# A change to a kernel

A Trainium2 kernel in raw Bass. Each change is traced through the code before it is run; then its result is given, and at the end why.

## The inputs

From the reference program:

~~~python
D_MODEL = 1024
BATCH = 1
SEQ = 128
DEPTH = 2
DEC_BATCH = 1
DEC_SEQ = 128
PAST_LEN = 128
GRID_W = 64
NORM_EPS = 1e-6
MLA_HEADS = 4
MLA_NOPE = 128
MLA_ROPE = 64
MLA_V = 128
Q_LORA = 384
KV_LORA = 256
ROPE_BASE = 10000.0
MLA_SCALE = (MLA_NOPE + MLA_ROPE) ** -0.5
Q_BLOCK = 128
GDN_HEADS = 4
GDN_DK = 64
GDN_DV = 64
GDN_CONV = 3
GDN_CHUNK = 64
RWKV_HEADS = 4
RWKV_N = 64
RWKV_W_LORA = 64
RWKV_A_LORA = 64
RWKV_G_LORA = 128
RWKV_GN_EPS = 64e-5
N_EXPERTS = 64
TOP_K = 8
N_GROUPS = 8
TOPK_GROUPS = 4
D_EXPERT = 256
D_SHARED = 256
ROUTE_SCALE = 2.5
MOE_BLOCK = 128
MLA_W = MLA_HEADS * MLA_V
GDN_QK = GDN_HEADS * GDN_DK
GDN_W = GDN_HEADS * GDN_DV
RWKV_W = RWKV_HEADS * RWKV_N
MIX_W = MLA_W + GDN_W + RWKV_W
GDN_CONV_CH = 2 * GDN_QK + GDN_W
P_MLA = Q_LORA + KV_LORA + MLA_ROPE
P_GDN = GDN_CONV_CH + GDN_W + 4 * GDN_HEADS
P_RWKV = 3 * RWKV_W + 2 * RWKV_W_LORA + 2 * RWKV_A_LORA + RWKV_G_LORA
P_IN = P_MLA + P_GDN + P_RWKV
~~~

The reference program's inputs, by name, type and shape:

~~~text
x_prompt: float32 [1, 128, 1024]
x_sample: float32 [1, 128, 1024]
cache_mla_ckv: float32 [1, 2, 128, 256]
cache_mla_kpe: float32 [1, 2, 128, 64]
state_gdn: float32 [1, 2, 2, 4, 64, 64]
state_rwkv: float32 [1, 2, 2, 4, 64, 64]
c: float32 [1, 1024]
c_ctx: float32 [1024]
ada_w: float32 [2, 1024, 6144]
ada_b: float32 [2, 6144]
norm1: float32 [2, 1024]
w_in: float32 [2, 1024, 2896]
mla_q_norm: float32 [2, 384]
mla_w_uq: float32 [2, 384, 768]
mla_kv_norm: float32 [2, 256]
mla_w_ukv: float32 [2, 256, 1024]
gdn_conv: float32 [2, 3, 768]
gdn_a_log: float32 [2, 2, 4]
gdn_dt_bias: float32 [2, 2, 4]
gdn_norm: float32 [2, 64]
rwkv_mu_prev: float32 [2, 1152]
rwkv_mu_next: float32 [2, 1152]
rwkv_w0: float32 [2, 2, 256]
rwkv_w2: float32 [2, 2, 64, 256]
rwkv_a0: float32 [2, 2, 256]
rwkv_a2: float32 [2, 2, 64, 256]
rwkv_g2: float32 [2, 128, 256]
rwkv_k_k: float32 [2, 256]
rwkv_k_a: float32 [2, 256]
rwkv_r_k: float32 [2, 4, 64]
rwkv_gn_w: float32 [2, 256]
rwkv_gn_b: float32 [2, 256]
w_out: float32 [2, 1024, 1024]
norm2: float32 [2, 1024]
moe_router: float32 [2, 1024, 64]
moe_bias: float32 [2, 64]
moe_w_gu: float32 [2, 64, 1024, 512]
moe_w_down: float32 [2, 64, 256, 1024]
shared_w_gu: float32 [2, 1024, 512]
shared_w_down: float32 [2, 256, 1024]
norm_f: float32 [1024]
~~~

## The kernel

This version passes the check below. Parts that the changes do not touch are left out, as marked.

~~~python
from contextlib import ExitStack
import numpy as np
import concourse.bass as bass
from concourse import mybir
F32 = mybir.dt.float32
I32 = mybir.dt.int32
BF16 = mybir.dt.bfloat16
U32 = mybir.dt.uint32
ALU = mybir.AluOpType
ACT = mybir.ActivationFunctionType
AX = mybir.AxisListType.X
T = 128
D = 1024
KD = D // 128
LAYERS = 2
EPS = 1e-6
HEADS = 4
NOPE, ROPE, VDIM = 128, 64, 128
# ... lines 19 to 34 left out
EXPERTS = 64
FF = 256
ROUTE_SCALE = 2.5
TOP_K = 8
BIG = 1e30
CAP = 64
PAIRS_MAIN = EXPERTS // 2
# ... lines 42 to 47 stand in the diff
SHIFTED = [Z_G + CONV * c for c in range(2)] + [Z_R + CONV * c for c in range(3)]
CONSTS = {}
CW = 0
for _n, _w in [("ident", 128), ("ones", 128), ("tri0", 128), ("tri1", 128), ("strict0", 128), ("strict1", 128),
               ("cen0", 128), ("cen1", 128), ("prev", 128), ("next", 128), ("half0", 1), ("half1", 1),
               ("cos", 64), ("sin", 64), ("before", 64), ("iota", 2 * T + CAP), ("index", 64)] + \
# ... lines 54 to 56 left out
def constants():
# ... lines 58 to 61 left out
    half = ROPE // 2
    inv = ROPE_BASE ** (-np.arange(0, half, 2) / half)
# ... lines 64 to 125 left out
class Tiles:
# ... lines 127 to 147 left out
    def emptied(self, l, name):
        return self.rank[l][name]
# ... lines 150 to 154 left out
PIECES = [pieces(l) for l in range(LAYERS)]
SLOTS = 4
# ... lines 157 to 166 left out
def ring_pieces(l, s):
    return ring_in_at(l, len(PIECES[l]) - SLOTS + s)
DOWN_LAYER = [16 * EXPERTS // SLOTS + 16 * PAIRS_MORE * (s < 2) + 16 * (s == 3) for s in range(SLOTS)]
def build(nc, a, consts, outs):
    tiles = Tiles()
    y_prompt, y_sample, new_ckv, new_kpe, new_gdn, new_rwkv = outs
    with ExitStack() as ctx:
        def sb(name, n, parts=128):
            return ctx.enter_context(nc.sbuf_tensor(name, [parts, n], F32))
        def sem(name):
            return ctx.enter_context(nc.semaphore(name))
        ring = [sb(f"ring{s}", 4096) for s in range(SLOTS)]
        W1 = sb("W1", 8192)
        PR = sb("PR", 7168)
# ... lines 181 to 183 left out
        Z = sb("z", 6144)
        GB = sb("gateB", 4096)
        SP = sb("small_params", 3088)
        SM = sb("small", 1624)
        most = ctx.enter_context(nc.sbuf_tensor("more_blocks", [128, 1 + 2 * MORE], I32))
        P = ctx.enter_context(nc.psum_tensor("P", [128, 8, 512], F32))
        def cst(name, parts=128):
            o, w = CONSTS[name]
            return C[0:parts, o:o + w]
        def many(ap, *dims):
            p, n = ap.shape
            return ap.rearrange("p (a n) -> p a n", a=1).to_broadcast([p, dims[0], n])
# ... lines 196 to 198 left out
        def v3(ap, k):
            return ap.rearrange("p (k n) -> p k n", k=k)
# ... lines 201 to 236 left out
        comb = sm["comb"].rearrange("p (g e) -> p g e", g=2)
# ... lines 238 to 271 left out
        for name, w in [("lw", 512), ("a", 512), ("kd", 512), ("Bf", 512), ("Kf", 512), ("R", 512), ("SA", 512),
                        ("gate", 256), ("kk", 256), ("w2", 512), ("a2", 512), ("g2", 256), ("wdT", 512),
                        ("oacc", 256)]:
            nat[name] = PR[:, o:o + w]
# ... lines 276 to 284 left out
        sq = nat["wdT"]
        oacc = nat["oacc"]
        sout = nat["a2"][0:64, :]
        down = [v3(W1[:, 2048 * s:2048 * s + 2048], 2) for s in range(SLOTS)]
        xe = [v3(PR[:, 1024 * i:1024 * i + 1024], KD) for i in range(2)]
# ... lines 290 to 308 stand in the diff
        xs = v3(PR[:, 2048:4096], 2)
        xs1 = v3(W1[:, 0:2048], 2)
        xo = v3(PR[:, 4096:6144], 2)
        normf = W1[:, 0:D]
        const_in = sem("const_in")
# ... lines 314 to 317 left out
        ring_in = [sem(f"ring_in{s}") for s in range(SLOTS)]
        down_in = [sem(f"down_in{s}") for s in range(SLOTS)]
        filled = sem("tile_filled")
        empty = {"V": sem("tile_emptied_v"), "A": sem("tile_emptied_a")}
# ... lines 322 to 360 left out
        ckv_out = sem("ckv_stored")
        state_ready = sem("state_ready")
        state_out = sem("state_stored")
        logit_v = sem("logits_copied")
# ... lines 365 to 370 stand in the diff
        sh_turn = sem("shared_act_turned")
        sh_ready = sem("shared_actT_ready")
        sh_y = sem("shared_y_full")
        cnt_ready = sem("counts_ready")
        oh_ready = sem("onehot_ready")
        xT_full = sem("xT_full")
        xT = {"A": sem("xT_ready_a"), "V": sem("xT_ready_v")}
        g_full = sem("gu_full")
        silu_e = sem("pair_silu")
        act_done = sem("pair_act")
        t_full = sem("act_turned")
        t_ready = sem("turned_ready")
        y_full = sem("y_full")
        y_out_e = {"A": sem("y_emptied_a"), "V": sem("y_emptied_v")}
        summed = sem("pairs_summed")
        own_step = sem("own_step")
# ... lines 387 to 389 left out
        narrow_turns = sem("narrow_turns")
        block = ctx.enter_context(nc.Block())
        @block.sync
        def _(sp):
            def chunk(ap):
                return ap.rearrange("a (k p) n -> p (a k) n", p=128)
            def pairs(ap):
                return ap.rearrange("a (p k) n -> p (a k) n", p=128)
# ... lines 398 to 401 left out
            for l in range(LAYERS):
                def piece(i, k, n, src):
                    if i >= SLOTS:
                        sp.wait_ge(filled, tiles.filled(l, last_tile(PIECES[l][i - SLOTS])))
                    dst = ring[i % SLOTS][:, 0:k * n]
                    if len(src.shape) == 3:
                        sp.dma_start(v3(dst, k), src).then_inc(ring_in[i % SLOTS], 16)
                    else:
                        dst = dst.rearrange("p (h k n) -> p h k n", h=2, k=k // 2)
                        for h in range(2):
                            sp.dma_start(dst[:, h, :, :], src[:, h, :, :]).then_inc(ring_in[i % SLOTS], 16)
# ... lines 413 to 420 stand in the diff
                        c = what[1]
                        piece(i, KD, ZW[c], blocks(a["w_in"][l:l + 1, :, 512 * c:512 * c + ZW[c]]))
                    elif what[0] == "w_out":
                        n = what[1]
                        piece(i, KD, 512, chunk(a["w_out"][l:l + 1, :, 512 * n:512 * n + 512]))
                    elif what == "uq":
                        piece(i, 3, 768, chunk(a["mla_w_uq"][l:l + 1, :, :]))
                    elif what == "ukv":
                        piece(i, 2, 1024, chunk(a["mla_w_ukv"][l:l + 1, :, :]))
                    elif what == "router":
                        piece(i, 2, 4 * EXPERTS, whole(a["moe_router"][l:l + 1, :, :]))
                    else:
                        piece(i, 2, 8 * FF, whole(a["shared_w_gu"][l:l + 1, :, :]))
                sp.wait_ge(mixed, l * 2 + 2)
                sp.wait_ge(state_out, l * 32 + 32)
                sp.dma_start(down[3], pairs(a["shared_w_down"][l:l + 1, :, :])).then_inc(down_in[3], 16)
                gu_all = a["moe_w_gu"].rearrange("l e k n -> (l e) k n")
                dn_all = a["moe_w_down"].rearrange("l e k n -> (l e) k n")
                base = l * PAIRS_LAYER
                def load_gu(s, e):
                    sp.dma_start(v3(ring[s][:, :], 2), whole(gu_all[bass.ds(e, 1), :, :])).then_inc(ring_in[s], 16)
                def load_down(s, e):
                    sp.dma_start(down[s], pairs(dn_all[bass.ds(e, 1), :, :])).then_inc(down_in[s], 16)
                def main_pair(p, u, first):
                    for i in range(2):
                        s = 2 * u + i
                        if first:
                            if s < 3:
                                sp.wait_ge(filled, tiles.filled(l, last_tile(PIECES[l][len(PIECES[l]) - SLOTS + s])))
                            else:
                                sp.wait_ge(sh_full, l * 2 + 2)
                        elif i == 0:
                            sp.wait_ge(g_full, base + p - 1)
                        sp.nop().then_inc(own_step, 1)
                        load_gu(s, l * EXPERTS + 2 * p + i)
                    for i in range(2):
                        s = 2 * u + i
                        if first and s == 3:
                            sp.wait_ge(sh_y, l + 1)
                        elif not first and i == 0:
                            sp.wait_ge(y_full, base + p - 1)
                        sp.nop().then_inc(own_step, 1)
                        load_down(s, l * EXPERTS + 2 * p + i)
                for u in range(2):
                    main_pair(u, u, True)
                with sp.Fori(1, PAIRS_MAIN // 2) as it:
                    for u in range(2):
                        main_pair(2 * it + u, u, False)
# ... lines 469 to 488 stand in the diff
            sp.dma_start(normf, a["norm_f"].rearrange("(a n) -> a n", a=1).partition_broadcast(128)
                         ).then_inc(normf_in, 16)
            for g, dst in enumerate((y_prompt, y_sample)):
                sp.wait_ge(y_ready, g + 1)
                sp.dma_start(dst[0], xo[:, g, :]).then_inc(y_out, 16)
            sp.wait_ge(y_out, 32)
            sp.wait_ge(ckv_out, 32 * LAYERS)
            sp.wait_ge(state_out, 32 * LAYERS)
        @block.tensor
        def _(pe):
            def tile(l, name):
                settled[0] = False
                i = tiles.index[l][name]
                assert i == order[0], name
# ... lines 503 to 506 left out
            def need(l, name):
                pe.wait_ge(empty[tiles.who[l][name]], tiles.emptied(l, name))
            def turn_narrow(out, src, unit):
                if not settled[0]:
                    pe.nop().then_inc(narrow_turns, 1)
# ... lines 512 to 516 left out
            cT = v3(sm["cT"], KD)
            for l in range(LAYERS):
                order[0] = 0
                pe.wait_ge(x_done, l + 1)
                def piece(i):
                    pe.wait_ge(ring_in[i % SLOTS], ring_in_at(l, i))
# ... lines 523 to 535 stand in the diff
                    b = tile(l, ("modT", la, j))
                    need(l, ("ada", la, j))
                    for k in range(4):
                        last = pe.transpose(b[:, 128 * k:128 * k + 128], stage.rearrange("r (p k) -> r k p", k=4)[:, k, :],
                                            ident)
                    last.then_inc(filled, 1)
                def gate(w, q, h):
                    b = tile(l, ("gate", w, q, h))
                    for k in range(4):
                        last = mm(b[:, 128 * k:128 * k + 128],
                                  modT[:, l, 2 + 3 * w, 4 * h + k, q:q + 1].to_broadcast([128, T]), ident, True, True)
# ... lines 547 to 577 left out
                for g in range(2):
# ... lines 579 to 581 left out
                    for c, c0 in enumerate(SHIFTED):
                        for s, shift in (("zp", "prev"), ("zn", "next")):
                            b = tile(l, (s, g, c))
                            mm(b[:, 0:CONV], cst(shift), z[:, g, c0:c0 + CONV], True, True).then_inc(filled, 1)
# ... lines 586 to 888 left out
                        bk = tile(l, ("rows", g, n))
# ... lines 890 to 893 left out
                bk = tile(l, ("pos",))
# ... lines 895 to 897 left out
                sh_banks = [n for n in range(8) if n != tiles.bank(l, ("pos",))]
                sums, xy, tb, gb = sh_banks[0:4], sh_banks[4:6], sh_banks[6], tiles.bank(l, ("pos",))
# ... lines 900 to 909 left out
                mm(bk[:, 128:192], cst("ones"), chosen[:, 1, :], False, True).then_inc(filled, 1)
                assert order[0] == len(tiles.order[l])
                pe.wait_ge(down_in[3], l * DOWN_LAYER[3] + 16)
                for g in range(2):
# ... lines 914 to 916 left out
                    for f in range(2):
                        last = pe.transpose(P[:, tb, 128 * f:128 * f + 128], act_[g][:, 128 * f:128 * f + 128], ident)
                    last.then_inc(sh_turn, 1)
                    pe.wait_ge(sh_ready, l * 2 + (g + 1))
                    for n in range(2):
                        for f in range(2):
                            last = pe.matmul(P[:, sums[2 * g + n], :], actT[g][:, f, :],
                                             down[3][:, f, 512 * n:512 * n + 512], start=f == 0, stop=f == 1,
                                             skip_group_check=True)
                last.then_inc(sh_y, 1)
                need(l, ("pos",))
                base = l * PAIRS_LAYER
                def gather(i, n, free=None):
                    pe.wait_ge(oh_ready, n + 1)
                    if free is not None:
                        for eng in "AV":
# ... lines 933 to 942 stand in the diff
                        pe.wait_ge(ring_in[s0 + s], loaded[s])
                    for eng in "AV":
                        pe.wait_ge(xT[eng], n + 1)
                    if free is not None:
                        pe.wait_ge(act_done, free)
                    pe.nop().then_inc(narrow_turns, 1)
                    for k in range(KD):
                        for s in range(2):
                            last = pe.matmul(P[64 * s:64 * s + 64, gb, :], xe[i][:, k, 64 * s:64 * s + 64],
                                             v3(ring[s0 + s][:, :], KD)[:, k, :], start=k == 0, stop=k == KD - 1,
                                             skip_group_check=True)
                    last.then_inc(g_full, 1)
                def turn(i, n, free=None):
                    pe.wait_ge(act_done, n + 1)
                    if free is not None:
                        pe.wait_ge(t_ready, free)
                    pe.nop().then_inc(narrow_turns, 1)
                    for f in range(2):
                        pe.transpose(P[:, tb, 128 * f:128 * f + 128], act_[i][:, 128 * f:128 * f + 128], ident)
                    for g in range(2):
                        last = pe.transpose(P[:, tb, 256 + 128 * g:384 + 128 * g], ow[i][:, g, :], ident)
                    last.then_inc(t_full, 1)
                def down_proj(i, n, s0, loaded, free=None):
                    for s in range(2):
                        pe.wait_ge(down_in[s0 + s], loaded[s])
                    pe.wait_ge(t_ready, n + 1)
                    if free is not None:
                        for eng in "AV":
                            pe.wait_ge(xT[eng], free)
                    pe.nop().then_inc(narrow_turns, 1)
                    for h in range(2):
                        for f in range(2):
                            for s in range(2):
                                last = pe.matmul(P[64 * s:64 * s + 64, xy[h], :], aeT[i][:, f, 64 * s:64 * s + 64],
                                                 down[s0 + s][:, f, 512 * h:512 * h + 512], start=f == 0, stop=f == 1,
                                                 skip_group_check=True)
                    last.then_inc(y_full, 1)
                def combine(i, n):
                    for eng in "AV":
                        pe.wait_ge(y_out_e[eng], n + 1)
                    pe.nop().then_inc(narrow_turns, 1)
                    for g in range(2):
                        for h in range(2):
                            last = pe.matmul(P[:, sums[2 * g + h], :], ohT[i][:, g, :],
                                             yo[i][:, 512 * h:512 * h + 512], start=False, stop=True,
                                             skip_group_check=True)
                    return last
                def main_pair(p, u, it, first=False, final=False):
                    n = base + p
                    s0 = 2 * u
                    gate_up(u, n, s0, [ring_pieces(l, s) + 16 * (it + 1) for s in (s0, s0 + 1)], None if first and u == 0 else n)
                    if not (final and u == 1):
                        gather(1 - u, n + 1, None if first and u == 0 else n)
                    turn(u, n, None if first and u == 0 else n)
                    if not (first and u == 0):
# ... lines 998 to 1003 stand in the diff
                with pe.Fori(1, PAIRS_MAIN // 2 - 1) as it:
                    for u in range(2):
                        main_pair(2 * it + u, u, it)
                for u in range(2):
                    main_pair(PAIRS_MAIN - 2 + u, u, PAIRS_MAIN // 2 - 1, final=True)
                combine(1, base + (PAIRS_MAIN - 1)).then_inc(summed, 1)
# ... lines 1010 to 1028 stand in the diff
                return ap[l:l + 1, :].partition_broadcast(128)
            def f(l, name):
                act.wait_ge(filled, tiles.filled(l, name))
                return P[:, tiles.bank(l, name), :]
            def done(ins, name):
                assert tiles.rank[now[0]][name] == cnt[0] + 1 and tiles.who[now[0]][name] == "A", name
                cnt[0] += 1
                ins.then_inc(empty["A"], 1)
            cnt, now = [0], [0]
            c16 = v3(sm["c16"], 2)
            for g, src in enumerate((a["c_ctx"].rearrange("(a n) -> a n", a=1), a["c"])):
                act.dma_start(c16[:, g, :], src.rearrange("a (p k) -> p (a k)", p=128)).then_inc(c_in, 16)
            act.dma_start(C[:, 0:128], consts[:, 0:128]).then_inc(ident_in, 16)
            for g, src in enumerate((a["x_prompt"], a["x_sample"])):
# ... lines 1043 to 1052 left out
            for l in range(LAYERS):
# ... lines 1054 to 1165 left out
                for pi, p in enumerate(PAIRS):
                    kind, g = p
                    if kind == "gdn":
# ... lines 1169 to 1172 left out
                        if g == 0:
                            act.wait_ge(gates_v, l * 4 + 4)
                            act.wait_ge(empty["V"], tiles.emptied(l, ("decay",)))
# ... lines 1176 to 1202 left out
                    else:
# ... lines 1204 to 1260 left out
                        done(act.activation(nat["R"], f(l, name), ACT.Copy, scale=-1.0), name)
# ... lines 1262 to 1266 left out
                for g in range(2):
                    for n in range(2):
                        name = ("mixT", g, n)
                        done(act.activation(hT[:, 4 * n:4 * n + 4, 128 * g:128 * g + 128], v3(f(l, name), 4), ACT.Copy),
                             name)
                act.wait_ge(empty["V"], tiles.emptied(l, ("out", 1, 1)))
                norm(1, l * 2 + 2)
                for g in range(2):
                    act.wait_ge(logit_v, l * 4 + (2 * g + 1))
                    act.activation(sm["scores"], sm["scores"], ACT.Sigmoid).then_inc(logit_a, 1)
# ... lines 1277 to 1283 stand in the diff
                for g in range(2):
                    act.wait_ge(sh_full, l * 2 + (g + 1))
                    act.activation(sg[g], P[:, gub[g], 0:FF], ACT.Silu).then_inc(sh_silu, 1)
                for g in range(2):
                    act.wait_ge(sh_turn, l * 2 + (g + 1))
                    act.activation(actT[g][:, :, :].rearrange("p f t -> p (f t)"), P[:, tb, 0:256], ACT.Copy
                                   ).then_inc(sh_ready, 1)
                base = l * PAIRS_LAYER
                xy, gb = sh_banks[4:6], tiles.bank(l, ("pos",))
                def x_half(i, n):
                    act.wait_ge(xT_full, n + 1)
                    act.activation(xe[i][:, 0:4, :], v3(P[:, xy[0], :], 4), ACT.Copy).then_inc(xT["A"], 1)
                def silu(i, n):
                    act.wait_ge(g_full, n + 1)
                    act.activation(sg[i], P[:, gb, 0:FF], ACT.Silu).then_inc(silu_e, 1)
                def turned(i, n):
                    act.wait_ge(t_full, n + 1)
                    act.activation(tT[i], P[:, tb, :], ACT.Copy).then_inc(t_ready, 1)
                def y_half(i, n):
                    act.wait_ge(y_full, n + 1)
                    act.activation(yo[i][:, 0:512], P[:, xy[0], :], ACT.Copy).then_inc(y_out_e["A"], 1)
                def main_pair(p, u, final=False):
                    n = base + p
                    silu(u, n)
                    if not (final and u == 1):
                        x_half(1 - u, n + 1)
                    turned(u, n)
                    y_half(u, n)
                x_half(0, base)
                with act.Fori(0, PAIRS_MAIN // 2 - 1) as it:
                    for u in range(2):
                        main_pair(2 * it + u, u)
                for u in range(2):
                    main_pair(PAIRS_MAIN - 2 + u, u, final=True)
# ... lines 1318 to 1334 stand in the diff
                act.drain()
                act.nop().then_inc(ss_ready, 1)
            act.wait_ge(ss_eps, 2 * LAYERS + 1)
            act.activation(sm["rs"][:, 0:2], sm["ss"][:, 2:4], ACT.Ln)
            act.drain()
            act.activation(sm["rs"][:, 2:4], sm["rs"][:, 0:2], ACT.Exp, scale=-0.5).then_inc(rs_ready, 1)
        @block.vector
        def _(dve):
            def f(l, name):
                dve.wait_ge(filled, tiles.filled(l, name))
                return P[:, tiles.bank(l, name), :]
            def done(ins, name):
                assert tiles.rank[now[0]][name] == cnt[0] + 1 and tiles.who[now[0]][name] == "V", name
                cnt[0] += 1
                ins.then_inc(empty["V"], 1)
            def tt(out, p, q, op):
                return dve.tensor_tensor(out, p, q, op)
# ... lines 1352 to 1363 left out
            for l in range(LAYERS):
# ... lines 1365 to 1383 left out
                def take_ada(la, j):
# ... lines 1385 to 1399 left out
                    dve.nop().then_inc(own_step if j == 0 else mod_ready, 1)
# ... lines 1401 to 1546 left out
                for pi, p in enumerate(PAIRS):
                    kind, g = p
                    if kind == "gdn":
                        if g == 0:
                            dve.wait_ge(filled, tiles.filled(l, ("mla", 1, 3)))
# ... lines 1552 to 1696 left out
                    if g:
                        name = ("S0T", g)
                        b = f(l, name)
                        dve.wait_ge(empty["A"], tiles.emptied(l, ("cc", g)))
# ... lines 1701 to 1744 left out
                for n in range(2):
                    for g in range(2):
                        name = ("out", n, g)
                        cols = slice(512 * n, 512 * n + 512)
# ... lines 1749 to 1798 left out
                sh_banks = [n for n in range(8) if n != tiles.bank(l, ("pos",))]
# ... lines 1800 to 1805 left out
                dve.scalar_tensor_tensor(out=moe["pos"], in0=bk[:, 0:128], scalar=1.0, in1=moe["chosen"], op0=ALU.add,
                                         op1=ALU.mult)
                done(dve.tensor_copy(moe["cnt"], bk[:, 128:192]), name)
                assert cnt[0] == max(r for n, r in tiles.rank[l].items() if tiles.who[l][n] == "V")
                dve.drain()
                dve.nop().then_inc(cnt_ready, 1)
                dve.tensor_scalar(moe["pos"], moe["pos"], -1.0, None, ALU.add)
                dve.drain()
                base = l * PAIRS_LAYER
                sums, xy, gb = sh_banks[0:4], sh_banks[4:6], tiles.bank(l, ("pos",))
# ... lines 1816 to 1819 left out
                def select(i, e):
                    ramp = cst("iota")[:, 0:CAP].rearrange("p (a b c) -> p a b c", a=1, b=1).to_broadcast([128, 2, 2, CAP])
                    tt(two(oh[i]), ramp, spread(pos[:, :, bass.ds(e, 2)]), ALU.is_equal)
                    dve.drain()
                    tt(two(ow[i]), two(oh[i]), spread(comb[:, :, bass.ds(e, 2)]), ALU.mult).then_inc(oh_ready, 1)
                def x_half(i, n):
                    dve.wait_ge(xT_full, n + 1)
                    dve.tensor_copy(xe[i][:, 4:8, :], v3(P[:, xy[1], :], 4)).then_inc(xT["V"], 1)
                def gated(i, n):
                    dve.wait_ge(silu_e, n + 1)
                    tt(by_chunk(act_[i]), by_chunk_in(P[:, gb, FF:2 * FF]), by_chunk_in(sg[i]), ALU.mult
                       ).then_inc(act_done, 1)
                def y_half(i, n):
                    dve.wait_ge(y_full, n + 1)
                    dve.tensor_copy(yo[i][:, 512:1024], P[:, xy[1], :]).then_inc(y_out_e["V"], 1)
                def main_pair(p, u, final=False):
                    n = base + p
                    gated(u, n)
                    if not (final and u == 1):
                        x_half(1 - u, n + 1)
                    if not final:
                        dve.wait_ge(t_full, n + 1)
                        dve.nop().then_inc(own_step, 1)
                        select(u, 2 * p + 4)
                    y_half(u, n)
                select(0, 0)
                select(1, 2)
                x_half(0, base)
                with dve.Fori(0, PAIRS_MAIN // 2 - 1) as it:
                    for u in range(2):
                        main_pair(2 * it + u, u)
                for u in range(2):
                    main_pair(PAIRS_MAIN - 2 + u, u, final=True)
# ... lines 1853 to 1881 stand in the diff
                    for h in range(2):
                        cols = slice(512 * h, 512 * h + 512)
                        tt(xs[:, g, cols], P[:, sums[2 * g + h], :], gateB[:, 1, g, cols], ALU.mult)
                dve.drain()
# ... lines 1886 to 1894 left out
        def _(pool):
            pool.memset(sm["cT"], 0.0).then_inc(zeroed, 1)
            pool.wait_ge(const_in, 16)
            for l in range(LAYERS):
                pool.wait_ge(mix_c, l + 1)
                for g in range(2):
                    for c, c0 in enumerate(SHIFTED):
                        pool.wait_ge(filled, tiles.filled(l, ("zn", g, c)))
                        zc = z[:, g, c0:c0 + CONV]
                        pool.tensor_tensor(zc, zc, mix3[:, 2, CONV * c:CONV * c + CONV], ALU.mult).then_inc(z_mid, 1)
                for pi, p in enumerate(PAIRS):
                    for k in range(LEVELS):
                        if k == 0:
                            pool.wait_ge(at_ready, l * 4 + (pi + 1))
                            pool.wait_ge(filled, tiles.filled(l, ("kk", p[1]) if p[0] == "gdn" else ("R", p[1])))
# ... lines 1910 to 1912 left out
                            pool.wait_ge(tt_ready, l * 4 + (pi + 1))
                        else:
                            pool.wait_ge(filled, tiles.filled(l, ("X", p, k - 2, 1)))
                        for d in range(2):
# ... lines 1917 to 1922 stand in the diff
                pool.nop().then_inc(own_step, 1)
                pool.tensor_scalar(row["over"], row["cnt"], float(CAP), None, ALU.is_gt)
                for c in (2, 3):
                    pool.drain()
                    pool.tensor_scalar(row["hold"], row["cnt"], float(c * CAP), None, ALU.is_gt)
# ... lines 1928 to 1930 left out
                pool.tensor_copy(row["first"], row["over"])
                pool.drain()
                src, dst = row["first"], row["scan"]
                for k in range(6):
                    step = 1 << k
                    pool.tensor_tensor(dst[:, step:], src[:, step:], src[:, 0:EXPERTS - step], ALU.add)
# ... lines 1937 to 2007 left out
~~~

## The check

Each version is built for the chip and then run in the instruction-level simulator with its race detector on. The run must end, and the outputs must be finite and agree with the reference within bounds. A version can fail by a data race, a semaphore race, a deadlock, NaN or inf, wrong values, a read of memory that it has not written, or a refusal by the build. The simulator fills memory that was never written with NaN and refuses most reads of bytes that still belong to an earlier tile.

## Change 1, to the kernel above

~~~diff
--- before.py
+++ after.py
@@ -42,6 +42,7 @@
 MORE = TOP_K * 2 * T // CAP
 PAIRS_MORE = MORE // 2
 PAIRS_LAYER = PAIRS_MAIN + PAIRS_MORE
+MORE_STEPS = [(0, 1), (1, 4), (4, PAIRS_MORE)]
 NOWHERE = 2 * T
 LEVELS = 7
 CONV = 384
@@ -290,19 +291,23 @@
         yo = [PR[:, 2048 + 1024 * i:3072 + 1024 * i] for i in range(2)]
         sg = [PR[:, 6144 + 256 * i:6400 + 256 * i] for i in range(2)]
         act_ = [PR[:, 6656 + 256 * i:6912 + 256 * i] for i in range(2)]
-        rows = v3(PR[:, 4096:6144], 2)
+        rows = v3(PR[:, 2048:4096], 2)
+        rows_hi = v3(PR[:, 4096:5120].bitcast(BF16), 2)
+        rows_mid = v3(PR[:, 5120:6144].bitcast(BF16), 2)
+        rows_lo = v3(Z[:, 5120:6144].bitcast(BF16), 2)
         o = 0
         moe = {}
         for name, w in [("chosen", 128), ("pos", 128), ("cnt", 64), ("actT0", 256), ("actT1", 256),
-                        ("oh0", 256), ("oh1", 256), ("ow0", 256), ("ow1", 256), ("tT0", 512), ("tT1", 512),
+                        ("oh0", 128), ("oh1", 128), ("ow0", 256), ("ow1", 256), ("tT0", 512), ("tT1", 512),
                         ("first", 64), ("over", 64), ("scan", 64), ("slot", 64), ("hold", 64),
                         ("hit", 64 * MORE // 2), ("eid", MORE), ("off", MORE), ("sum", MORE)]:
             moe[name] = Z[:, o:o + w]
             o += w
-        assert o <= 6144
+        assert o <= 5120
         actT = [v3(moe[f"actT{i}"], 2) for i in range(2)]
         chosen, pos = v3(moe["chosen"], 2), v3(moe["pos"], 2)
-        oh, ow = ([v3(moe[f"{n}{i}"], 2) for i in range(2)] for n in ("oh", "ow"))
+        oh = [v3(moe[f"oh{i}"].bitcast(BF16), 2) for i in range(2)]
+        ow = [v3(moe[f"ow{i}"], 2) for i in range(2)]
         tT = [moe[f"tT{i}"] for i in range(2)]
         aeT = [v3(t[:, 0:256], 2) for t in tT]
         ohT = [v3(t[:, 256:512], 2) for t in tT]
@@ -365,6 +370,7 @@
         logit_a = sem("scores_ready")
         chosen_ready = sem("chosen_ready")
         most_ready = sem("most_ready")
+        rows_split = sem("rows_split")
         sh_full = sem("shared_gu_full")
         sh_silu = sem("shared_silu")
         sh_act = sem("shared_act")
@@ -413,8 +419,8 @@
                 for i, what in enumerate(PIECES[l]):
                     if what[0] == "ada":
                         la, j = what[1:]
-                        n = 4 * j + PIECES[l][:i].count(what)
-                        piece(i, KD, 512, pairs(a["ada_w"][la:la + 1, :, 512 * n:512 * n + 512]))
+                        q = PIECES[l][:i].count(what)
+                        piece(i, 2, 2048, pairs(a["ada_w"][la:la + 1, :, 2048 * j:2048 * j + 2048])[:, 2 * q:2 * q + 2, :])
                         if l == 0 and i == SLOTS - 1:
                             sp.dma_start(C[:, 128:], consts[:, 128:]).then_inc(const_in, 16)
                     elif what[0] == "w_in":
@@ -469,20 +475,34 @@
                 sp.wait_ge(most_ready, l + 1)
                 sp.nop().then_inc(own_step, 1)
                 more_here = sp.value_load(most[0:1, 0:1], min_val=0, max_val=MORE)
-                with sp.Fori(0, PAIRS_MORE) as j:
-                    with sp.If(2 * j < more_here):
-                        sp.wait_ge(y_full, base + j + PAIRS_MAIN)
+                def more_pair(j, first=False):
+                    e = [sp.value_load(most[0:1, bass.ds(2 * j + (1 + s), 1)], min_val=0, max_val=EXPERTS - 1)
+                         for s in range(2)]
+                    sp.wait_ge(g_full if first else y_full, base + j + (PAIRS_MAIN - first))
+                    sp.nop().then_inc(own_step, 1)
+                    for s in range(2):
+                        load_gu(s, l * EXPERTS + e[s])
+                    if first:
+                        sp.wait_ge(y_full, base + (PAIRS_MAIN - 1))
                         sp.nop().then_inc(own_step, 1)
-                        for s in range(2):
-                            e = sp.value_load(most[0:1, bass.ds(2 * j + (1 + s), 1)], min_val=0, max_val=EXPERTS - 1)
-                            load_gu(s, l * EXPERTS + e)
-                            load_down(s, l * EXPERTS + e)
+                    for s in range(2):
+                        load_down(s, l * EXPERTS + e[s])
+                def no_more(n):
+                    for s in range(2):
+                        sp.nop().then_inc(ring_in[s], 16 * n)
+                        sp.nop().then_inc(down_in[s], 16 * n)
+                for j0, j1 in MORE_STEPS:
+                    with sp.If(2 * j0 < more_here):
+                        if j1 == j0 + 1:
+                            more_pair(j0, first=True)
+                        else:
+                            with sp.Fori(j0, j1) as j:
+                                with sp.If(2 * j < more_here):
+                                    more_pair(j)
+                                with sp.Else():
+                                    no_more(1)
                     with sp.Else():
-                        sp.wait_ge(y_full, base + j + PAIRS_MAIN)
-                        sp.nop().then_inc(own_step, 1)
-                        for s in range(2):
-                            sp.nop().then_inc(ring_in[s], 16)
-                            sp.nop().then_inc(down_in[s], 16)
+                        no_more(j1 - j0)
                 sp.wait_ge(y_full, base + PAIRS_LAYER)
                 sp.nop().then_inc(own_step, 1)
             sp.wait_ge(x_done, LAYERS + 1)
@@ -523,13 +543,16 @@
                     return ring[i % SLOTS]
                 i = 0
                 def ada(la, j, at):
-                    ws = [v3(piece(at + t)[:, :], KD) for t in range(4)]
                     b = tile(l, ("ada", la, j))
-                    pe.nop().then_inc(narrow_turns, 1)
-                    for k in range(KD):
-                        for t in range(4):
-                            last = pe.matmul(b[32 * t:32 * t + 32, :], cT[:, k, :], ws[t][:, k, :], start=k == 0,
-                                             stop=k == KD - 1, skip_group_check=True)
+                    for q in range(4):
+                        w = v3(piece(at + q)[:, :], 2)
+                        if q == 0:
+                            pe.nop().then_inc(narrow_turns, 1)
+                        for k in range(2):
+                            for t in range(4):
+                                last = pe.matmul(b[32 * t:32 * t + 32, :], cT[:, 2 * q + k, :],
+                                                 w[:, k, 512 * t:512 * t + 512], start=q == 0 and k == 0,
+                                                 stop=q == 3 and k == 1, skip_group_check=True)
                     last.then_inc(filled, 1)
                     pe.nop().then_inc(narrow_turns, 1)
                 def turn_ada(la, j):
@@ -933,10 +956,12 @@
                             pe.wait_ge(y_out_e[eng], free)
                     pe.nop().then_inc(narrow_turns, 1)
                     for k in range(KD):
-                        for g in range(2):
-                            last = pe.matmul(P[:, xy[k // 4], 128 * (k % 4):128 * (k % 4) + 128],
-                                             rows[:, g, 128 * k:128 * k + 128], oh[i][:, g, :],
-                                             start=g == 0, stop=g == 1, skip_group_check=True)
+                        for q, part in enumerate((rows_hi, rows_mid, rows_lo)):
+                            for g in range(2):
+                                last = pe.matmul(P[:, xy[k // 4], 128 * (k % 4):128 * (k % 4) + 128],
+                                                 part[:, g, 128 * k:128 * k + 128], oh[i][:, g, :],
+                                                 start=q == 0 and g == 0, stop=q == 2 and g == 1,
+                                                 skip_group_check=True)
                     last.then_inc(xT_full, 1)
                 def gate_up(i, n, s0, loaded, free=None):
                     for s in range(2):
@@ -998,6 +1023,7 @@
                         combine(1 - u, n - 1)
                     down_proj(u, n, s0, [l * DOWN_LAYER[s] + 16 * (it + 1) + 16 * (s == 3) for s in (s0, s0 + 1)],
                               None if final and u == 1 else n + 2)
+                pe.wait_ge(rows_split, l * 2 + 2)
                 gather(0, base)
                 for u in range(2):
                     main_pair(u, u, 0, first=True)
@@ -1010,19 +1036,30 @@
                 pe.wait_ge(most_ready, l + 1)
                 pe.nop().then_inc(own_step, 1)
                 more_here = pe.value_load(most[0:1, 0:1], min_val=0, max_val=MORE)
-                with pe.Fori(0, PAIRS_MORE) as j:
-                    with pe.If(2 * j < more_here):
-                        n = base + j + PAIRS_MAIN
-                        gather(0, n, n)
-                        gate_up(0, n, 0, [ring_pieces(l, s) + 16 * (j + 1) + 16 * EXPERTS // SLOTS
-                                          for s in range(2)], n)
-                        turn(0, n, n)
-                        down_proj(0, n, 0, [l * DOWN_LAYER[s] + 16 * (j + 1) + 16 * EXPERTS // SLOTS
-                                            for s in range(2)])
-                        combine(0, n).then_inc(summed, 1)
+                def more_pair(j):
+                    n = base + j + PAIRS_MAIN
+                    gather(0, n, n)
+                    gate_up(0, n, 0, [ring_pieces(l, s) + 16 * (j + 1) + 16 * EXPERTS // SLOTS
+                                      for s in range(2)], n)
+                    turn(0, n, n)
+                    down_proj(0, n, 0, [l * DOWN_LAYER[s] + 16 * (j + 1) + 16 * EXPERTS // SLOTS
+                                        for s in range(2)])
+                    combine(0, n).then_inc(summed, 1)
+                def no_more(n):
+                    for sm_ in (xT_full, g_full, t_full, y_full, summed):
+                        pe.nop().then_inc(sm_, n)
+                for j0, j1 in MORE_STEPS:
+                    with pe.If(2 * j0 < more_here):
+                        if j1 == j0 + 1:
+                            more_pair(j0)
+                        else:
+                            with pe.Fori(j0, j1) as j:
+                                with pe.If(2 * j < more_here):
+                                    more_pair(j)
+                                with pe.Else():
+                                    no_more(1)
                     with pe.Else():
-                        for sm_ in (xT_full, g_full, t_full, y_full, summed):
-                            pe.nop().then_inc(sm_, 1)
+                        no_more(j1 - j0)
         @block.scalar
         def _(act):
             def row(ap, l):
@@ -1277,7 +1314,9 @@
                 for g in range(2):
                     for n in range(2):
                         name = ("rows", g, n)
-                        done(act.activation(rows[:, g, 512 * n:512 * n + 512], f(l, name), ACT.Copy), name)
+                        cols = slice(512 * n, 512 * n + 512)
+                        act.activation(rows[:, g, cols], f(l, name), ACT.Copy)
+                        done(act.activation(rows_hi[:, g, cols], f(l, name), ACT.Copy), name)
                 assert cnt[0] == max(r for n, r in tiles.rank[l].items() if tiles.who[l][n] == "A")
                 sh_banks = [n for n in range(8) if n != tiles.bank(l, ("pos",))]
                 gub, tb = sh_banks[4:6], sh_banks[6]
@@ -1318,17 +1357,28 @@
                 act.wait_ge(most_ready, l + 1)
                 act.nop().then_inc(own_step, 1)
                 more_here = act.value_load(most[0:1, 0:1], min_val=0, max_val=MORE)
-                with act.Fori(0, PAIRS_MORE) as j:
-                    with act.If(2 * j < more_here):
-                        n = base + j + PAIRS_MAIN
-                        x_half(0, n)
-                        silu(0, n)
-                        turned(0, n)
-                        y_half(0, n)
+                def more_pair(j):
+                    n = base + j + PAIRS_MAIN
+                    x_half(0, n)
+                    silu(0, n)
+                    turned(0, n)
+                    y_half(0, n)
+                def no_more(n):
+                    act.drain()
+                    for sm_ in (xT["A"], silu_e, t_ready, y_out_e["A"]):
+                        act.nop().then_inc(sm_, n)
+                for j0, j1 in MORE_STEPS:
+                    with act.If(2 * j0 < more_here):
+                        if j1 == j0 + 1:
+                            more_pair(j0)
+                        else:
+                            with act.Fori(j0, j1) as j:
+                                with act.If(2 * j < more_here):
+                                    more_pair(j)
+                                with act.Else():
+                                    no_more(1)
                     with act.Else():
-                        act.drain()
-                        for sm_ in (xT["A"], silu_e, t_ready, y_out_e["A"]):
-                            act.nop().then_inc(sm_, 1)
+                        no_more(j1 - j0)
             act.wait_ge(x_done, LAYERS + 1)
             for g in range(2):
                 act.activation(PR[:, 0:D], x[:, g, :], ACT.Square, accum_out=sm["ss"][:, g:g + 1])
@@ -1853,29 +1903,40 @@
                 dve.wait_ge(most_ready, l + 1)
                 dve.nop().then_inc(own_step, 1)
                 more_here = dve.value_load(most[0:1, 0:1], min_val=0, max_val=MORE)
-                with dve.Fori(0, PAIRS_MORE) as j:
-                    with dve.If(2 * j < more_here):
-                        n = base + j + PAIRS_MAIN
-                        dve.wait_ge(t_full, n)
-                        dve.nop().then_inc(own_step, 1)
-                        for s in range(2):
-                            e = dve.value_load(most[0:1, bass.ds(2 * j + (1 + s), 1)], min_val=0, max_val=EXPERTS - 1)
-                            at = dve.value_load(most[0:1, bass.ds(2 * j + (1 + MORE + s), 1)], min_val=0, max_val=NOWHERE)
-                            half = slice(CAP * s, CAP * s + CAP)
-                            ramp = many(cst("iota")[:, bass.ds(at, CAP)], 2)
-                            tt(oh[0][:, :, half], ramp, pos[:, :, bass.ds(e, 1)].to_broadcast([128, 2, CAP]),
-                               ALU.is_equal)
-                            dve.drain()
-                            last = tt(ow[0][:, :, half], oh[0][:, :, half],
-                                      comb[:, :, bass.ds(e, 1)].to_broadcast([128, 2, CAP]), ALU.mult)
-                        last.then_inc(oh_ready, 1)
-                        x_half(0, n)
-                        gated(0, n)
-                        y_half(0, n)
+                def more_pair(j):
+                    n = base + j + PAIRS_MAIN
+                    dve.wait_ge(t_full, n)
+                    dve.nop().then_inc(own_step, 1)
+                    for s in range(2):
+                        e = dve.value_load(most[0:1, bass.ds(2 * j + (1 + s), 1)], min_val=0, max_val=EXPERTS - 1)
+                        at = dve.value_load(most[0:1, bass.ds(2 * j + (1 + MORE + s), 1)], min_val=0, max_val=NOWHERE)
+                        half = slice(CAP * s, CAP * s + CAP)
+                        ramp = many(cst("iota")[:, bass.ds(at, CAP)], 2)
+                        tt(oh[0][:, :, half], ramp, pos[:, :, bass.ds(e, 1)].to_broadcast([128, 2, CAP]),
+                           ALU.is_equal)
+                        dve.drain()
+                        last = tt(ow[0][:, :, half], oh[0][:, :, half],
+                                  comb[:, :, bass.ds(e, 1)].to_broadcast([128, 2, CAP]), ALU.mult)
+                    last.then_inc(oh_ready, 1)
+                    x_half(0, n)
+                    gated(0, n)
+                    y_half(0, n)
+                def no_more(n):
+                    dve.drain()
+                    for sm_ in (oh_ready, xT["V"], act_done, y_out_e["V"]):
+                        dve.nop().then_inc(sm_, n)
+                for j0, j1 in MORE_STEPS:
+                    with dve.If(2 * j0 < more_here):
+                        if j1 == j0 + 1:
+                            more_pair(j0)
+                        else:
+                            with dve.Fori(j0, j1) as j:
+                                with dve.If(2 * j < more_here):
+                                    more_pair(j)
+                                with dve.Else():
+                                    no_more(1)
                     with dve.Else():
-                        dve.drain()
-                        for sm_ in (oh_ready, xT["V"], act_done, y_out_e["V"]):
-                            dve.nop().then_inc(sm_, 1)
+                        no_more(j1 - j0)
                 dve.wait_ge(summed, (l + 1) * (1 + PAIRS_MORE))
                 dve.nop().then_inc(own_step, 1)
                 for g in range(2):
@@ -1917,6 +1978,14 @@
                             last = pool.tensor_tensor(Lm[k % 2][:, d, :, :], AT[:, d, :, :],
                                                       many(cst(f"level{k}_{d}"), HEADS), ALU.mult)
                         last.then_inc(lm_ready, 1)
+                for g in range(2):
+                    pool.wait_ge(empty["A"], tiles.emptied(l, ("rows", g, 1)))
+                    pool.tensor_tensor(rows[:, g, :], rows[:, g, :], rows_hi[:, g, :], ALU.subtract)
+                    pool.drain()
+                    pool.tensor_copy(rows_mid[:, g, :], rows[:, g, :])
+                    pool.drain()
+                    pool.tensor_tensor(rows_lo[:, g, :], rows[:, g, :], rows_mid[:, g, :], ALU.subtract
+                                       ).then_inc(rows_split, 1)
                 row = {n: moe[n][0:1, :] for n in ("cnt", "first", "over", "scan", "slot", "hold", "hit", "eid", "off",
                                                    "sum")}
                 pool.wait_ge(cnt_ready, l + 1)
~~~

### Trace

1. The hunks in order.
 - Constants: `MORE_STEPS = [(0, 1), (1, 4), (4, PAIRS_MORE)]`.
 - Buffers: `rows` moves to `PR[:, 2048:4096]`; bf16 `rows_hi` and `rows_mid` are in `PR[:, 4096:6144]`, `rows_lo` in `Z[:, 5120:6144]`; `oh` becomes bf16.
 - New semaphore `rows_split`.
 - Sync: `ada` pieces become 2 k-rows by 2048 columns.
 - Sync: overflow loop becomes `more_pair`/`no_more` over three steps; this touches `ring_in[0..1]`, `down_in[0..1]`, `g_full`, `y_full`.
 - Tensor `ada`: four pieces in sequence, k inside.
 - Tensor `gather`: three bf16 parts, six matmuls per output block.
 - Tensor: `pe.wait_ge(rows_split, l * 2 + 2)`; stepped overflow loop.
 - Scalar: `rows` and `rows_hi` written; stepped loop.
 - Vector: stepped loop.
 - Pool: splits `rows` into mid and lo.

2. Sizes. MORE = 8*2*128/64 = 32, PAIRS_MORE = 16, PAIRS_MAIN = 32. The steps cover 1 + 3 + 12 = 16 pairs. The `moe` widths: 320 + 512 + 256 + 512 + 1024 + 320 + 1024 + 96 = 4064, under the asserted 5120. `oh0` has 128 fp32 columns, which are 256 bf16, so `[128, 2, 128]` holds. `rows_hi` has 2048 bf16, so `[128, 2, 1024]` holds. All spaces fit.

3. `ada`. The DRAM row is 8p + k; the slice `[:, 2 * q:2 * q + 2, :]` pairs with `cT[:, 2 * q + k, :]`, and columns `512 * t` of a 2048 block at `2048 * j` equal the old n = 4j + t. For t = 0..3 the outputs sit on partitions 32t to 32t+31. Does the start at q = 0, k = 0 of t = 1 spoil t = 0? The Trainium skill's PSUM page clears per bank and quadrant, so each t owns its bits. The last is q = 3, k = 1. The piece is still one DMA of 16 on its slot, since the source has three dimensions. This closes.

4. `gather`. Both operands are bf16, the output is fp32 PSUM, and six matmuls run with start at q = 0, g = 0. The next column block's start clears bits in the bank but not data, and the earlier block is already complete, so no sum is lost. hi + mid + lo carry about 24 bits and `oh` holds 0 or 1, so the values hold.

5. Who writes the parts before PE reads them? ACT writes `rows[:, g, cols]`, then `rows_hi`, and `done` is on the second. Both read one PSUM tile, and ACT is a strict FIFO. Pool waits `empty["A"]` at `("rows", g, 1)`, subtracts, drains, copies to mid, drains, writes lo with `rows_split`. That is two increments a layer; PE waits `l * 2 + 2` before `gather(0, base)`. Pool touches SBUF only. `yo` shares bytes with `rows`, but the first `yo` write follows `y_full`, which follows that gather. `rows_lo` lies over z of g = 1, columns 2224 up. The printed chain to it runs through the rows tiles on PE, which follow the mixers; the full list of z readers is left out. `oh` is rewritten by `select` only after `t_full`, and `turn` follows `gather` on PE. No fault is shown here.

6. Sync, `more_pair(0, first=True)`. It waits `g_full >= base + 31`, which means pair 30's gate_up has finished, the last user of rings 0 and 1 (pair 31 uses 2 and 3). Then it waits `y_full >= base + 31`: pair 30's down is finished, so `down[0..1]` is free. These early loads are safe. For j >= 1 the wait is `y_full >= base + j + 32`, pair j-1 of the overflow. This closes too.

7. Sync, `no_more`. The removed Else had `sp.wait_ge(y_full, base + j + PAIRS_MAIN)` before `sp.nop().then_inc(ring_in[s], 16)`. The new one has no wait:
 `sp.nop().then_inc(ring_in[s], 16 * n)` and the same for `down_in[s]`.
 Is some DMA still in flight on those semaphores, with PE waiting for it? Take more_here = 2. Step (0, 1) issues `load_gu(0, ...)`, `load_gu(1, ...)`, `load_down(0, ...)`, `load_down(1, ...)`. Step (1, 4) tests 2 < 2, false, so `no_more(3)` runs next on the same sequencer: each of `ring_in[0..1]` and `down_in[0..1]` rises by 48. Step (4, 16) adds 192. Nothing stands between.

8. With R = `ring_pieces(l, 0) + 256`, the value after main pairs, PE's `more_pair(0)` waits `ring_in[0] >= R + 16`. The DMA alone should supply those 16. The nop supplies 48 at once, so the wait passes at R + 48 with the weights not landed. A 4096-column fp32 tile is 2 MiB, several microseconds; the nop waits for none of it. The DMA page of the Trainium skill says an intermediate count does not tell which bytes have landed, and that only the completion semaphore orders. For `down_in[0]` it is the same: the wait there can also be met by the nop.

9. Does some value of more_here avoid it?
 - more_here = 0: step (0, 1) calls `no_more(1)` with no wait on PE's progress. SP's last waits were `g_full >= base + 30` and `y_full >= base + 30` for pair 31, plus `most_ready`. Both PE conditions concern pair 29. Pair 30's load on `ring_in[0]` may still be in flight while PE waits in `gate_up(30)` for `ring_pieces + 16 * 16`. The nop's 16 can fill in for it. `load_down` of pair 30, issued after `y_full >= base + 29`, is exposed in the same way.
 - more_here between 3 and 30: inside a Fori, `no_more(1)` runs right after the last `more_pair(j)` has issued its loads, or a whole later step is skipped at once.
 - more_here of 31 or 32 takes every pair and never calls it. That would need nearly all of 2048 assignments (256 tokens by 8) in overflow blocks beyond the first 64 of each expert, while every expert on the way uses its first block too; 2048/64 = 32 blocks in all, so 31 overflow blocks cannot come about from counts.
 So every reachable value meets an unordered increment.

10. The other engines' skips. PE, ACT and DVE raise their counters by n. PE's `y_full` nop comes after `combine`, which waited `y_out_e`, after all earlier `y_full`. DVE waits `summed` for the full sum, so order among increments there does not matter. ACT and DVE drain first. The final `sp.wait_ge(y_full, base + PAIRS_LAYER)` balances at 48 a layer. Counts are right and no cycle is seen; the fault is in SP's order only.

11. Weighing. Splitting and gather hold. SP's bare increments of `ring_in` and `down_in` beside in-flight DMAs, with PE waiting on the same semaphores, are present whichever branch is taken. The consequence would be PE reading a buffer while the DMA writes it, but the first thing wrong is a wait that two unordered increments can meet. A semaphore race is the forecast, with a data race on the ring as the nearer alternative.

Verdict before the run: it fails with a semaphore race (chance of passing: 5 in 100).

### Result

The version failed with a semaphore race.

~~~text
SemaphoreRace: PE (I-3597) waits for semaphore $105 ring_in0 >= 416, which can be met by SP (I-245) (incremented it to 416) and also by SP (I-343) (incremented it to 464), SP (I-422) (incremented it to 656): on hardware the wait may pass after either.
~~~

## Trying a fix

Steps 7 and 8 found it: PE's wait `ring_in0 >= 416` counts SP's I-245 (to 416), while I-343 (+48, to 464) and I-422 (+192, to 656) fit `no_more(3)` and `no_more(12)`. Each skip, on `down_in` too, needs the dropped `y_full` wait at its first skipped pair.

~~~diff
--- before.py
+++ after.py
@@ -488,5 +488,7 @@
                     for s in range(2):
                         load_down(s, l * EXPERTS + e[s])
-                def no_more(n):
+                def no_more(j, n):
+                    sp.wait_ge(y_full, base + j + PAIRS_MAIN)
+                    sp.nop().then_inc(own_step, 1)
                     for s in range(2):
                         sp.nop().then_inc(ring_in[s], 16 * n)
@@ -501,7 +503,7 @@
                                     more_pair(j)
                                 with sp.Else():
-                                    no_more(1)
+                                    no_more(j, 1)
                     with sp.Else():
-                        no_more(j1 - j0)
+                        no_more(j0, j1 - j0)
                 sp.wait_ge(y_full, base + PAIRS_LAYER)
                 sp.nop().then_inc(own_step, 1)
~~~

`y_full` at `base + j + PAIRS_MAIN` follows PE's ring and down waits of every earlier pair, so the bare increments come after the waits they could have met. PE's own skips raise `y_full` by the same step sizes without waiting for SP, so no cycle arises and totals stay unchanged. The remaining risk is a second fault in unprinted uses of the moved `rows` or of `rows_lo`, hidden so far. Chance of passing: 82 in 100.

The patched version passed the check.

The pass confirms that the restored wait removes the semaphore race and that nothing else failed behind it; the patched version was not run on a chip. The patch cures the fault on `ring_in`; no run tested the `down_in` order alone. SP's credits no longer run ahead of PE's waits for the pairs that are taken, while the stepped skips and the early loads of `more_pair(0, first=True)` stay. The try's "Each skip" and "needs" are too strict. Between two skips in a row PE makes no new wait on these semaphores, so the first skip's wait covers the second, and an SP wait for the counted increments of `ring_in` and `down_in` would order the credits as well.

## Why change 1 failed

For a wait for at least a count that counts DMA increments, as here, an increment that it did not count is safe only if that increment is ordered after the wait, or after the increments that it counted. The removed Else had `sp.wait_ge(y_full, base + j + PAIRS_MAIN)` before its bare increments, and that protected these lines.

A chip could be harmed too: the Trainium skill's DMA page says that only the full completion increment shows that the data landed, so a wait passed early lets the matmuls read weights that have not arrived.

The trace in hindsight. The forecast was right, and steps 7 and 8 decided it.

Step 9 has a false claim: "31 overflow blocks cannot come about from counts". With `over` as `cnt` above 64, 31 experts of 65 rows need 2015 of the 2048 assignments and give 31 overflow blocks. Then 2·15 = 30 is below 31, every pair is taken and `no_more` is never called. So "every reachable value meets an unordered increment" is false as well, and so is step 11's "present whichever branch is taken".

Step 5 rested on left-out z readers. The patched version keeps that layout and the split, and its pass settles those doubts, and the risk that the try's forecast named, for this check only.

To carry over. When a loop's skip branch is merged or moved and credits semaphores that DMAs also increment, check that each bare increment is still ordered after the consumer's waits that it could meet, or after the DMA increments that those waits count.
